# A change to a kernel

A Trainium2 kernel in raw Bass. Each change is traced through the code before it is run; then its result is given, and at the end why.

## The inputs

From the reference program:

~~~python
D_MODEL = 2048
BATCH = 1
SEQ = 256
DEPTH = 2
CTX_LEN = 256
GRID_W = 64
HEAD_DIM = 128
N_HEADS = (D_MODEL // 2) // HEAD_DIM
N_KV_HEADS = N_HEADS // 4
GQA_GROUP = N_HEADS // N_KV_HEADS
Q_WIDTH = N_HEADS * HEAD_DIM
KV_WIDTH = N_KV_HEADS * HEAD_DIM
N_FOURIER_GROUPS = 4
FOURIER_WIDTH = D_MODEL // 2
FOURIER_GROUP_DIM = FOURIER_WIDTH // N_FOURIER_GROUPS
EVEN_IN_WIDTH = FOURIER_WIDTH + Q_WIDTH + 2 * KV_WIDTH
EVEN_MIX_WIDTH = FOURIER_WIDTH + Q_WIDTH
WINDOW = 128
BLOCK = 128
ATTN_SCALE = HEAD_DIM ** -0.5
ROPE_THETA = 10000.0
ROPE_AXIS_DIM = HEAD_DIM // 2
CONV_WIDTH = 3
CONV_DIM = D_MODEL
D_FF = 4 * D_MODEL
N_MOD = 6
NORM_EPS = 1e-6
NEG_INF = -1e30
kernel_name = "hybrid_fourier_swa_shortconv_dit"
_drawn_inputs = setup_inputs
def setup_inputs(seed: int = 0) -> dict:
    key = jax.random.key(seed)
    ks = jax.random.split(key, 16)
    n_att = (DEPTH + 1) // 2
    n_conv = DEPTH // 2
    def nrm(k, shape, fan_in):
        return jax.random.normal(k, shape, jnp.float32) * fan_in ** -0.5
    return {
        "x": jax.random.normal(ks[0], (BATCH, SEQ, D_MODEL), jnp.float32),
        "c": jax.random.normal(ks[1], (BATCH, D_MODEL), jnp.float32),
        "ctx": jax.random.normal(ks[2], (BATCH, CTX_LEN, D_MODEL), jnp.float32),
        "c_ctx": jax.random.normal(ks[3], (D_MODEL,), jnp.float32),
        "w_mod": nrm(ks[4], (DEPTH, D_MODEL, N_MOD * D_MODEL), D_MODEL),
        "b_mod": 0.01 * jax.random.normal(ks[5], (DEPTH, N_MOD * D_MODEL), jnp.float32),
        "norm_gains": 1.0 + 0.01 * jax.random.normal(ks[6], (DEPTH, 4, D_MODEL), jnp.float32),
        "att_w_in": nrm(ks[7], (n_att, D_MODEL, EVEN_IN_WIDTH), D_MODEL),
        "att_sink": jax.random.normal(ks[8], (n_att, N_HEADS), jnp.float32),
        "att_w_out": nrm(ks[9], (n_att, EVEN_MIX_WIDTH, D_MODEL), EVEN_MIX_WIDTH),
        "conv_w_in": nrm(ks[10], (n_conv, D_MODEL, 3 * CONV_DIM), D_MODEL),
        "conv_w": nrm(ks[11], (n_conv, CONV_WIDTH, CONV_DIM), CONV_WIDTH),
        "conv_w_out": nrm(ks[12], (n_conv, CONV_DIM, D_MODEL), CONV_DIM),
        "mlp_w1": nrm(ks[13], (DEPTH, D_MODEL, D_FF), D_MODEL),
        "mlp_w2": nrm(ks[14], (DEPTH, D_FF, D_MODEL), D_FF),
    }
def setup_inputs(seed=0):
    import zlib
    import numpy as np
    out = dict(_drawn_inputs(seed))
    spreads = {}
    factors = {'b_mod': 2.704, 'norm_gains': 3.884, 'att_sink': 8.0}
    for name, (base, spread) in spreads.items():
        noise = np.random.default_rng([zlib.crc32(name.encode()), seed]).standard_normal(out[name].shape)
        drawn = base * np.exp(spread * noise) if base else spread * noise
        out[name] = __import__('jax').numpy.asarray(drawn.astype(out[name].dtype))
    for name, factor in factors.items():
        out[name] = (out[name] * factor).astype(out[name].dtype)
    return out
~~~

## The kernel

This version passes the check below. Parts that the changes do not touch are left out, as marked.

~~~python
from contextlib import ExitStack
import concourse.bass as bass
from concourse import mybir
F32 = mybir.dt.float32
F32R = mybir.dt.float32r
ALU = mybir.AluOpType
ACT = mybir.ActivationFunctionType
AX_X = mybir.AxisListType.X
RADD = bass.bass_isa.ReduceOp.add
P = 128
D = 2048
T = 256
KC = D // P
# ... lines 14 to 16 left out
SL = KC // CPS
# ... lines 18 to 23 left out
HALF = D // 2
UNIT = KC
START_SLABS = 4 * KC
START_F = 3 * KC
EARLY = 8
START_SLOTS = SLOTS + EARLY
PG_Q, PG_KV, PG_F, PG_WO = 0, 2, 3, 5
ATT_COLS = (1024, 1536, 2048, 0, 512)
PG_MLP = (9, 57)
PG_CONV, PG_CO = 41, 53
W_KV, W_F = 2 * SL, 3 * SL
def slab_of(pg):
    return SL * pg
UNITS = [(0, 4, 0), (0, 4, 1), (0, 3, 0), (0, 2, 0), (0, 2, 1), (0, 3, 1), (0, 5, 0),
         (1, 0, 0), (1, 0, 1), (1, 1, 0), (1, 1, 1), (1, 2, 0), (0, 5, 1), (1, 2, 1),
         (1, 3, 0), (1, 3, 1), (1, 4, 0), (1, 4, 1), (1, 5, 0), (1, 5, 1)]
# ... lines 40 to 45 stand in the diff
UNIT_AT = ((0,), (1,), (), (), (), (2,), (3,), ())
UNIT_EARLY = ((0, ((0,), (1,), (), (2,), (), (3,), (4,), ())), (5, ((0,), (1,), (), (2,), (), (3,), (4,), ())),
              (10, ((0,), (1,), (2,), (), (3,), (4,), (5,), ())), (16, ()))
def sums_before(pg):
    return 2 * pg - 1
def by_tokens(pg):
    return PG_F <= pg < PG_WO + 4 or PG_CO <= pg < PG_CO + 4 or any(
        pg0 <= pg < pg0 + 32 and (pg - pg0) % 8 >= 4 for pg0 in PG_MLP)
def copies_before(pg):
# ... lines 55 to 62 stand in the diff
    l, v, h = UNITS[u]
    return l * 6 * KC + v * KC + h * (KC // 2)
def backbone_program(nc, x_in, c_in, ctx_in, c_ctx, w_mod, b_mod, gains, att_w_in, sink, att_w_out,
                     conv_w_in, conv_w, conv_w_out, mlp_w1, mlp_w2, tables, out):
    with ExitStack() as ctx:
        def sb(name, shape, dt=F32):
            return ctx.enter_context(nc.sbuf_tensor(name, shape, dt))
        def sem(name):
            return ctx.enter_context(nc.semaphore(name))
        x = sb("x", [P, 2, D])
        u = sb("u", [P, KC, 2 * T], F32R)
        with nc.sbuf_tensor("early", [P, EARLY, 1024], F32) as early:
            pass
        h = sb("h", [P, KC, 2 * T], F32R)
        y = sb("y", [P, KC, T])
# ... lines 78 to 82 left out
        acc = sb("acc", [P, 2, HALF])
# ... lines 84 to 91 left out
        vt = sb("vt", [P, 12 * KC])
# ... lines 93 to 100 left out
        ps = ctx.enter_context(nc.psum_tensor("ps", [P, 8, 512], F32))
        ident, ones = tab[:, 0:128], tab[:, 128:256]
# ... lines 103 to 108 left out
        bT, cwT = small[:, 160:352], small[:, 352:400]
# ... lines 110 to 119 left out
        row = (red[:, :], acc[:, 1, :])
# ... lines 121 to 144 left out
        mix_used, mix_copied, first_row_ready, columns_done, gate_spread, gate_step = (sem(n) for n in (
            "mix_used", "mix_copied", "first_row_ready", "columns_done", "gate_spread", "gate_step"))
        hi_ready, lo_ready, slab_used, m_used = (sem(n) for n in ("hi_ready", "lo_ready", "slab_used", "m_used"))
# ... lines 148 to 154 left out
        acc_zeroed, unit_summed, unit_masked, unit_read, mod_ready = (sem(n) for n in (
            "acc_zeroed", "unit_summed", "unit_masked", "unit_read", "mod_ready"))
# ... lines 157 to 160 left out
        rows_landed, gs_ready, u_shifted, u_hi, u_ready, n_sums = (sem(n) for n in (
            "rows_landed", "gs_ready", "u_shifted", "u_hi", "u_ready", "n_sums"))
# ... lines 163 to 173 left out
        cv_ready, v_hi, conv_ready = sem("cv_ready"), sem("v_hi"), sem("conv_ready")
# ... lines 175 to 184 left out
        def left(slot, half):
            return ps[:, 4 * slot + 2 * half:4 * slot + 2 * half + 2, 0:T]
        def right(slot, half):
            return ps[:, 4 * slot + 2 * half:4 * slot + 2 * half + 2, T:2 * T]
        def two_tiles(bank):
            return ps[:, bank, :].rearrange("p (c t) -> p c t", c=2)
        def row_of(pg, a):
            return ps[:, 4 * (pg % 2) + a, :]
# ... lines 193 to 196 left out
        def _(sp):
            def rows(t):
                return t.rearrange("(c p) -> c p", p=P)
            stage = acc[:, 0, :]
# ... lines 201 to 209 left out
            def load_slab(w, s, src):
                if isinstance(w, int) and w < SLOTS:
# ... lines 212 to 219 left out
            def load_unit_slab(m, slot, l, k, col0):
                if not (isinstance(m, int) and m < 2):
                    sp.wait_ge(m_used, m - 1)
# ... lines 223 to 231 left out
            def stage_loads(w0, wt, row0, col0, un, n_m, l, mcol, ahead, early=False, gate_un=None):
                for i in range(4):
# ... lines 234 to 236 left out
                    load_step(w0 + SL * (i + 1), source, first_slab(un) + k0, k0, l, mcol, at if n_m else ())
# ... lines 238 to 256 left out
            def load_rows(j, half):
# ... lines 258 to 261 left out
                col = (2 + 3 * i) * D + c0
                sp.dma_start(bias_row,
                             b_mod[l, col:col + HALF].unsqueeze(0).broadcast_to([P, HALF])).then_inc(rows_landed, 16)
            def gate_rows(un):
                sp.wait_ge(mod_ready, un)
                n = GATES.index(un)
                load_rows((0, 0, 1, 2, 1, 2, 3, 3)[n], (0, 1, 0, 0, 1, 1, 0, 1)[n])
            def att_slab(w):
                i, s = divmod(w, SL)
                load_slab(w, w % SLOTS, group_slabs(wi, 0, ATT_COLS[i])(s) if i < PG_WO else out_slab(0)(s))
            def mix_pair(n):
                for i in (2 * n, 2 * n + 1):
                    if i >= SLOTS:
                        sp.wait_ge(mix_used, i - (SLOTS - 1))
                    un, k = MIX_UNITS[i // UNIT], i % UNIT
                    sp.dma_start(early[:, i % SLOTS, :], w_mod[0, k * P:(k + 1) * P, mcol(un):mcol(un) + HALF]
                                 ).then_inc(mix_landed[i % SLOTS], 16)
            def first_unit_slab(m):
                load_unit_slab(m, m % 2, 0, m % UNIT, mcol(m // UNIT))
            for w in range(SLOTS, SL):
                att_slab(w)
            sp.dma_start(tab[:, TAB_FIRST:TAB_W], tables[:, TAB_FIRST:TAB_W]).then_inc(tab_landed, 16)
            first_unit_slab(0)
            first_unit_slab(1)
            for w in range(SL, W_F + 6):
                att_slab(w)
                for m in FIRST_LOADS.get(w, ()):
                    first_unit_slab(m)
            for t in range(-1, 17):
                att_slab(W_F + t + 7)
                for m in FIRST_LOADS.get(W_F + t + 7, ()):
                    first_unit_slab(m)
                if t == -1:
# ... lines 295 to 303 stand in the diff
            gate_rows(3)
            stage_loads(slab_of(PG_WO), None, 0, 0, U_WO, 4, 0, mcol(U_WO), group_slabs(mlp_w1[0], 0, 0), True,
                        gate_un=4)
            def mlp_loads(l, u0, loop_units, ahead):
                w1, w2 = mlp_w1[l], mlp_w2[l]
                w0 = slab_of(PG_MLP[l])
                def quarter(q, un, n_m, ml, mc1, mc2, nxt, early=False, gate1=None, gate2=None):
                    stage_loads(w0 + q * 64, w1, 0, q * D, un, n_m, ml[0], mc1, group_slabs(w2, q * D, 0),
                                gate_un=gate1)
                    stage_loads(w0 + q * 64 + 32, w2, q * D, 0, un + 1, n_m, ml[1], mc2, nxt, early, gate2)
                if l == 0:
                    quarter(0, u0, 4, (0, 1), 5 * D, 0, group_slabs(w1, 0, D))
                else:
                    quarter(0, u0, 4, (1, 1), 5 * D, 5 * D + HALF, group_slabs(w1, 0, D))
                with sp.Fori(1, 3) as q:
# ... lines 319 to 326 left out
            for t in range(4):
                for j in range(3):
                    wt, col0 = ((ci, 2 * D + t * GW), (ci, t * GW), (ci, D + (t + 1) * GW) if t < 3 else (co, 0))[j]
                    un, k0 = conv_unit(3 * t + j)
                    load_step(slab_of(PG_CONV + 3 * t + j + 1), group_slabs(wt, 0, col0), first_slab(un) + k0, k0, 1,
                              mcol(un))
            stage_loads(slab_of(PG_CO), co, 0, 0, U_CO, 4, 1, mcol(U_CO), group_slabs(mlp_w1[1], 0, 0), True)
# ... lines 334 to 342 left out
        def _(pe):
            stage = acc[:, 0, :]
            pe.wait_ge(tab_landed, 16)
            pe.wait_ge(small_landed, 7 * 16)
            for n, col, dst in ((32, 0, 0), (128, 128, 32), (96, 256, 160), (96, 384, 256), (48, 512, 352)):
                last = pe.transpose(ps[:, 3, dst:dst + n], stage[0:n, col:col + 128], ident[0:n, 0:n])
            last.then_inc(small_t, 1)
            pe.matmul(ps[:, 2, 0:HEADS], ones[0:1, :], sinkr[:, :], start=True, stop=True).then_inc(sink_b, 1)
            def turn_pair(src, d0, b, bank, turned):
                for c in range(2):
                    for a in range(2):
                        k = 2 * b + c
                        last = pe.matmul(ps[:, bank, c * T + a * P:c * T + (a + 1) * P], src[:, a, k * P:(k + 1) * P],
                                         diag[:, d0 + a, :], start=True, stop=True)
                last.then_inc(turned, 1)
            def turn_rows(hv):
# ... lines 359 to 361 left out
                for c in range(8):
                    last = pe.matmul(ps[:, 5 if hv == 2 else 4, hv * 16 + 2 * c:hv * 16 + 2 * c + 2], row[hv % 2][:, c * P:(c + 1) * P],
# ... lines 364 to 383 left out
            def group_slab(pg, slot, src, s):
                for half in range(2):
                    for c in range(CPS):
                        k = s * CPS + c
                        for m in (2 * half, 2 * half + 1):
                            cols = slice(c * GW + m * P, c * GW + (m + 1) * P)
                            bank = ps[:, 4 * slot + m, :]
# ... lines 391 to 396 left out
            def first_group_slab(s):
                pe.wait_ge(lo_ready, s + 1)
                pe.wait_ge(u_ready, s + 1)
                group_slab(PG_Q, 0, u, s)
            pe.wait_ge(crs_ready, 1)
            for w in range(START_SLABS):
# ... lines 403 to 412 left out
                for n in range(2):
                    tile = 32 * ((k + 2 * n) % 4)
                    last = pe.matmul(ps[tile:tile + 32, (0, 2, 0, 6)[hv] + n, :], crs[:, k, :],
# ... lines 416 to 418 left out
                if w in PE_FIRST:
                    first_group_slab(PE_FIRST.index(w))
# ... lines 421 to 423 left out
            def group(pg, slot, src, slab_waits=None, ahead=None):
                w0 = slab_of(pg)
                for s in range(SL):
# ... lines 427 to 429 left out
                    if slab_waits is not None:
                        slab_waits(s)
                    group_slab(pg, slot, src, s)
            def token_group(pg, slot, src, slab_waits, closing=False, order=tuple(range(SL)), src2=None):
                w0 = slab_of(pg)
                def products(s, a):
                    for c in range(CPS):
                        k = order[s] * CPS + c
                        left_src = src2 if src2 is not None and k >= KC // 2 else src
                        high = left_src[:, k, a * P:(a + 1) * P]
                        low = left_src[:, k, T + a * P:T + (a + 1) * P]
                        cols = slice(c * GW, (c + 1) * GW)
                        o = ps[:, 4 * slot + a, :]
                        first, final = s == 0 and c == 0, s == SL - 1 and c == CPS - 1
                        pe.matmul(o, high, whi[:, s % SLOTS, cols], start=first, stop=False)
                        pe.matmul(o, high, wlo[:, s % SLOTS, cols], start=False, stop=False)
                        last = pe.matmul(o, low, whi[:, s % SLOTS, cols], start=False, stop=final)
                    return last
                def slab_waits_all(s):
                    pe.wait_ge(lo_ready, w0 + (s + 1))
                    if slab_waits is not None:
                        slab_waits(s)
                for s in range(SL - SLOTS if closing else SL):
                    slab_waits_all(s)
                    for a in range(2):
                        last = products(s, a)
                        if s == SL - 1 and a == 0:
                            last.then_inc(half_done, 1)
                    last.then_inc(slab_used, 1)
                if closing:
                    for s in range(SL - SLOTS, SL):
                        slab_waits_all(s)
                        last = products(s, 0)
                    last.then_inc(half_done, 1)
                    for s in range(SL - SLOTS, SL):
                        products(s, 1).then_inc(slab_used, 1)
            def group_kv():
                for s in range(SL):
                    pe.wait_ge(lo_ready, W_KV + s + 1)
                    pe.wait_ge(c_ready, s // 2 + 1)
                    for c in range(CPS):
                        k = s * CPS + c
                        for i, src in enumerate((u, h)):
                            for m in range(2):
                                cols = slice(c * GW + m * P, c * GW + (m + 1) * P)
                                o = ps[:, i, m * T:(m + 1) * T]
# ... lines 476 to 480 left out
                            for a in range(2):
                                cols = slice(c * GW + 2 * P, (c + 1) * GW)
                                o = ps[:, 2 + i, a * T:(a + 1) * T]
# ... lines 484 to 490 left out
            def as_u_comes(base):
                return lambda s: pe.wait_ge(u_ready, base + s + 1)
# ... lines 493 to 498 left out
            def fourier_slab(i):
# ... lines 500 to 503 left out
                for a in range(2):
                    o = ps[:, 4 + a, :]
# ... lines 506 to 516 left out
            def mix_slab(n):
                i, k = divmod(n, UNIT)
# ... lines 519 to 521 left out
                for half in range(2):
                    tile = 32 * ((k + 2 * half) % 4)
                    last = pe.matmul(ps[tile:tile + 32, 6 + half, :], crs[:, k, :],
# ... lines 525 to 527 left out
            def scores(un):
# ... lines 529 to 534 left out
                pe.matmul(ps[:, un % 2, :], qh[:, hd, qt * P:(qt + 1) * P], kT[:, hd // GQA, :],
                          start=True, stop=True).then_inc(s_done, 1)
            def turn_probs(un):
# ... lines 538 to 542 left out
                for kt in range(4):
                    last = pe.transpose(ps[:, 2, kt * P:(kt + 1) * P], prob[un % 2][:, kt * P:(kt + 1) * P],
                                        ident)
                last.then_inc(pt_done, 1)
            def values(hd):
# ... lines 548 to 550 left out
                for kt in range(4):
                    last = pe.matmul(ps[:, 3, (hd % 2) * T:(hd % 2 + 1) * T],
# ... lines 553 to 555 left out
            def token_dft(g):
# ... lines 557 to 561 left out
                for m in range(2):
                    for a in range(2):
                        last = pe.matmul(ps[:, 4 + m, :], fin[:, a, g * T + m * P:g * T + (m + 1) * P], dft[:, a, :],
                                         start=(a == 0), stop=(a == 1))
                    last.then_inc(fa_done, 1)
            def channel_dft(g):
# ... lines 568 to 572 left out
                for m in range(2):
                    for i in range(4):
                        trig, kc = divmod(i, 2)
                        last = pe.matmul(ps[:, g % 2, m * T:(m + 1) * T],
# ... lines 577 to 579 left out
            def unit_columns(un):
                src, pick = ((acc[:, 0, :], ones[:, 0:2]), (acc[:, 1, :], ones[:, 0:2]), (mix_row[0], sel))[un]
                for c in range(KC // 2):
                    last = pe.matmul(ps[:, 2, 16 * un + 2 * c:16 * un + 2 * c + 2], src[:, c * P:(c + 1) * P],
                                     pick, start=True, stop=True)
                if un == 2:
                    last.then_inc(columns_done, 1)
            for t in range(24):
                if t < 2 * SL:
                    fourier_slab(t)
                else:
                    stage_dft, g = DFT_ORDER[t - 2 * SL]
                    (channel_dft if stage_dft else token_dft)(g)
                if 0 <= t - 4 < 2 * HEADS:
                    turn_probs(t - 4)
                if 0 <= t - 2 < 2 * HEADS:
                    scores(t - 2)
                if t >= 7 and t % 2 and t // 2 - 3 < HEADS:
                    values(t // 2 - 3)
                for n in mix_slabs(t):
# ... lines 600 to 605 stand in the diff
                    unit_columns(t - 21)
            def spread_gate(i, bank):
                pe.wait_ge(first_row_ready, 1)
                for n in range(2):
# ... lines 610 to 615 stand in the diff
                if s == 1:
                    pe.wait_ge(mod_ready, 3)
                    spread_gate(0, 2)
                if s >= SL // 2:
                    pe.wait_ge(f_ready, s - SL // 2 + 1)
                if s == SL // 2 + 1:
                    pe.wait_ge(mix_copied, 3)
                    spread_gate(1, 6)
# ... lines 624 to 630 stand in the diff
                    for c in range(2):
                        k = 2 * b + c
                        last = pe.matmul(ps[:, turn_bank(slot, b), c * T + a * P:c * T + (a + 1) * P],
                                         x[:, a, k * P:(k + 1) * P], diag[:, a, :], start=True, stop=True)
                    if a:
                        last.then_inc(u_t, 1)
                def turn(b):
                    if b % 2 == 0:
                        pe.wait_ge(x_step, 8 * j + b + 2)
                    if b >= 4:
                        pe.wait_ge(u_shifted, 8 * (j + 1) + b - 3)
                    turn_pair(x, 0, b, turn_bank(slot, b), u_t)
                def ahead(s):
                    if s == 0:
                        for a in range(2):
# ... lines 646 to 650 left out
                    elif s < SL - 2:
                        turn(s + 2)
                return ahead
            def mlp_groups(l):
                pg0, n0 = PG_MLP[l], 32 * l
                def quarter(q, opened=False):
# ... lines 657 to 660 left out
                        group(q * 8 + (pg0 + i), (pg0 + i) % 2, u, as_u_comes((8, 24)[l]) if start else None,
                              turns(2 * l, (pg0 + 1) % 2) if start else None)
                    for i in range(4):
                        pe.wait_ge(sum_done, q * 16 + sums_before(pg0 + 4 + i - 1))
                        token_group(q * 8 + (pg0 + 4 + i), (pg0 + i) % 2, h, lambda s: pe.wait_ge(h_ready, q * 8 + (n0 + s + 1)),
                                    closing=(i == 3 and isinstance(q, int) and q == 3))
                quarter(0, opened=True)
                with pe.Fori(1, 3) as q:
                    quarter(q)
                quarter(3)
            mlp_groups(0)
            for i in range(12):
                if i:
                    pe.wait_ge(sum_done, sums_before(PG_CONV + i - 1))
                group(PG_CONV + i, (PG_CONV + i) % 2, u, None if i else as_u_comes(16),
# ... lines 676 to 682 stand in the diff
            def hi(w, s):
                act.wait_ge(w_landed[s], w * 4 + (16 - 4 * s))
                if not (isinstance(w, int) and w < SLOTS):
                    act.wait_ge(slab_used, w - (SLOTS - 1))
                act.activation(whi[:, s, :], raw[:, s, :], ACT.Copy).then_inc(hi_ready, 1)
            def step(w, evict=None, after=None, closing=False):
                for s in range(2 if closing else SL):
                    if s == 3 and evict:
                        evict()
                    hi(w + s, s % SLOTS)
                    if s == 3 and after:
                        after()
                if closing:
                    if evict:
# ... lines 697 to 708 left out
            def copy_row(hv):
                act.wait_ge(start_used, UNIT * (hv + 1))
# ... lines 711 to 715 left out
                act.activation(row[hv % 2].rearrange("p (m n) -> p m n", m=2), ps[:, bank:bank + 2, :],
# ... lines 717 to 792 left out
            def probabilities(un):
# ... lines 794 to 798 left out
                act.activation(prob[un % 2], ps[:, un % 2, :], ACT.Exp, bias=sm[:, 1, un:un + 1], scale=SCALE,
# ... lines 800 to 804 left out
            def probs_turned(un):
# ... lines 806 to 809 left out
                act.activation(probT[hd % 2][:, :, qt * P:(qt + 1) * P],
                               ps[:, 2, :].rearrange("p (k q) -> p k q", k=4), ACT.Copy).then_inc(pt_copied, 1)
            def token_transformed(g):
                if g >= 2:
                    act.wait_ge(fb_done, g - 1)
                for m in range(2):
                    act.wait_ge(fa_done, 2 * g + m + 1)
                    for trig, sign in ((0, 1.0), (1, -1.0)):
                        act.activation(ucs[g % 2][m][:, trig * T:(trig + 1) * T], ps[:, 4 + m, trig * T:(trig + 1) * T],
# ... lines 819 to 822 left out
            def o_high(hd):
                act.wait_ge(pv_done, hd + 1)
                act.activation(h[:, 8 + hd, 0:T], ps[:, 3, (hd % 2) * T:(hd % 2 + 1) * T], ACT.Copy).then_inc(o_hi, 1)
            def copy_mix_row(i):
                act.wait_ge(mix_used, UNIT * (i + 1))
                act.activation(mix_row[i].rearrange("p (m n) -> p m n", m=2), ps[:, 6:8, :],
                               ACT.Copy).then_inc(mix_copied, 1)
            for t in range(25):
                if t in MIX_COPIES:
                    copy_mix_row(MIX_COPIES.index(t))
# ... lines 833 to 930 left out
            for s in range(SLOTS, SL):
                hi(slab_of(PG_WO) + s, s % SLOTS)
            out_stage(0, PG_WO, slab_of(PG_MLP[0]))
# ... lines 934 to 949 left out
            out_stage(2, PG_CO, slab_of(PG_MLP[1]))
# ... lines 951 to 953 left out
        def _(dve):
# ... lines 955 to 957 left out
            def unit_slab(m, parity, un, k, acc_i):
                src = mraw[:, parity, :]
                dve.wait_ge(m_landed[parity], m * 8 + (16 - 8 * parity))
                dve.wait_ge(acc_zeroed, un - (POOL_FIRST - 1))
                if not (isinstance(m, int) and m == 0):
                    dve.wait_ge(m_used, m)
                a = acc[:, acc_i, :]
                dve.scalar_tensor_tensor(out=a, in0=src, scalar=cs[:, bass.ds(k, 1)], in1=a,
                                         op0=ALU.mult, op1=ALU.add).then_inc(m_used, 1)
            def first_unit_slab(m):
                un, k = divmod(m, UNIT)
                a, src = acc[:, un, :], mraw[:, m % 2, :]
                dve.wait_ge(m_landed[m % 2], 16 * (m // 2 + 1))
                if m:
                    dve.wait_ge(m_used, m)
                if k == 0:
                    dve.tensor_scalar(a, src, cs[:, k:k + 1], None, ALU.mult).then_inc(m_used, 1)
                else:
                    dve.scalar_tensor_tensor(out=a, in0=src, scalar=cs[:, k:k + 1], in1=a,
                                             op0=ALU.mult, op1=ALU.add).then_inc(m_used, 1)
# ... lines 978 to 980 left out
            def step(w, units, take=None, after=None, closing=False):
                for s in range(2 if closing else SL):
# ... lines 983 to 985 left out
                    units(s)
                    if s == 3 and after:
                        after()
                if closing:
                    if take:
                        take()
                    if after:
                        after()
            def stage_units(un, n_m, i, parity, early=False):
                k0, at = UNIT_EARLY[i] if early else (4 * i, UNIT_AT)
                def f(s):
                    if n_m and s < len(at):
                        unit_slabs(first_slab(un) + k0, un, k0, at[s], parity)
                return f
# ... lines 1000 to 1006 stand in the diff
                                  ALU.mult).then_inc(unit_masked, 1)
# ... lines 1008 to 1014 stand in the diff
                n = GATES.index(un)
                j, half = ((0, 0), (0, 1), (1, 0), (2, 0), (1, 1), (2, 1), (3, 0), (3, 1))[n]
                g = gate[j][:, half * HALF:(half + 1) * HALF]
                b = bias_row
                dve.wait_ge(rows_landed, 32 * (n + 1))
                dve.wait_ge(mod_ready, un)
                if n < 2:
                    dve.wait_ge(gate_spread, n + 1)
                    b2 = b.rearrange("p (m n) -> p m n", m=2)
# ... lines 1024 to 1035 stand in the diff
            dve.memset(crs, 0.0).then_inc(crs_zero, 1)
            dve.wait_ge(small_t, 1)
            dve.tensor_copy(small[:, :], ps[:, 3, 0:400]).then_inc(small_copied, 1)
            dve.wait_ge(sink_b, 1)
            dve.tensor_copy(nsink[:, 0, :], ps[:, 2, 0:HEADS])
            dve.tensor_scalar(nsink[:, 1, :], ps[:, 2, 0:HEADS], -1.0, None, ALU.mult).then_inc(sink_copied, 1)
            dve.wait_ge(silu_exp, 1)
            dve.tensor_scalar(sg[:, :], sg[:, :], 1.0, None, ALU.add).then_inc(silu_step, 1)
            dve.wait_ge(silu_step, 1)
            dve.reciprocal(sg[:, :], sg[:, :]).then_inc(silu_step, 1)
            dve.wait_ge(silu_step, 2)
            dve.wait_ge(small_copied, 1)
            dve.tensor_tensor(cs[:, :], cT, sg[:, :], ALU.mult).then_inc(silu_step, 1)
            def reciprocal_root(n, dst, src):
                dve.wait_ge(sd_ready, n)
# ... lines 1051 to 1059 left out
            def mixer_vector(what, col, c0, n):
                turned = ps[:, 5 if what and not c0 else 4, 32 * what + 2 * c0:32 * what + 2 * (c0 + n)].rearrange("p (c r) -> p c r", r=2)
                bias = bT[:, col + c0:col + c0 + n].unsqueeze(2).broadcast_to([P, n, 2])
                dve.tensor_tensor(pairs(modc[:, what, 2 * c0:2 * (c0 + n)]), turned, bias, ALU.add).then_inc(modc_step, 1)
            def shift_pair(n, gs, shift, dst, src):
                b = n % PAIRS
                for c in range(2):
                    k = 2 * b + c
                    last = dve.tensor_scalar(dst[:, c, :], src[:, c, :], gs[:, k], shift[:, k], ALU.mult, ALU.add)
                last.then_inc(u_shifted, 1)
            def pair_low(n, src):
                b = n % PAIRS
                dve.wait_ge(u_hi, n + 1)
                dve.tensor_tensor(u[:, 2 * b:2 * b + 2, T:2 * T], src, u[:, 2 * b:2 * b + 2, 0:T],
                                  ALU.subtract).then_inc(u_ready, 1)
# ... lines 1075 to 1090 left out
            dve.scalar_tensor_tensor(out=pairs(modc[:, 0, :]), in0=pairs(modc[:, 0, :]), scalar=1.0,
                                     in1=both(gT[:, 0:KC]), op0=ALU.add, op1=ALU.mult).then_inc(modc_step, 1)
# ... lines 1093 to 1117 left out
            def add_halves(pg, slot, half, dst):
                dve.wait_ge(b_copied, copies_before(pg) + half + 1)
                dve.tensor_tensor(dst, left(slot, half), tmp[half][:, :, :], ALU.add).then_inc(sum_done, 1)
            def rope(r, dst):
# ... lines 1122 to 1128 left out
                dve.tensor_tensor(dst, qs[r % 2], qsw[r % 2], ALU.add).then_inc(rope_done, 1)
            def query_group(i):
                for s in range(SL):
# ... lines 1132 to 1134 left out
                                dve.wait_ge(rope_done, half + 1)
                            add_halves(i, i % 2, half, qs[half])
                    lo(SL * (i + 1) + s, s % SLOTS)
                    for m in FIRST_SLABS[i][s]:
                        first_unit_slab(m)
                    if s in (2, 4):
                        context_low(2 * i + s // 2 - 1)
                    if s == 5:
                        rope(2 * i, qh[:, 4 * i:4 * i + 2, :])
                    if s == 6:
                        rope(2 * i + 1, qh[:, 4 * i + 2:4 * i + 4, :])
            dve.wait_ge(u_ready, 8)
            dve.wait_ge(tab_landed, 32)
            for i in range(2):
                query_group(i)
# ... lines 1150 to 1157 stand in the diff
            rope(4, kT[:, :, 0:T])
            dve.tensor_scalar(first_row, ones, sel[:, 0:1], None, ALU.mult).then_inc(first_row_ready, 1)
            def row_max(un):
                hd, qt = divmod(un, 2)
                dve.wait_ge(s_done, un + 1)
                far = ps[:, un % 2, (1 - qt) * P:(2 - qt) * P]
                dve.tensor_tensor(far, far, masks[qt], ALU.add).then_inc(masked, 1)
                dve.wait_ge(masked, un + 1)
                dve.tensor_reduce(sm[:, 0, un:un + 1], ps[:, un % 2, :], AX_X, ALU.max).then_inc(max_ready, 1)
                dve.wait_ge(max_ready, un + 1)
                dve.tensor_scalar(sm[:, 1, un:un + 1], sm[:, 0, un:un + 1], -SCALE, nsink[:, 1, hd:hd + 1],
                                  ALU.mult, ALU.min).then_inc(negm_ready, 1)
            def denominator(un):
                dve.wait_ge(p_ready, un + 1)
                col = slice(un, un + 1)
                dve.tensor_tensor(sm[:, 4, col], sm[:, 3, col], sm[:, 2, col], ALU.add).then_inc(den_ready, 1)
                dve.wait_ge(den_ready, un + 1)
                dve.reciprocal(sm[:, 4, col], sm[:, 4, col]).then_inc(rden_ready, 1)
            def o_low(hd):
                dve.wait_ge(o_hi, hd + 1)
                dve.tensor_tensor(h[:, 8 + hd, T:2 * T], ps[:, 3, (hd % 2) * T:(hd % 2 + 1) * T], h[:, 8 + hd, 0:T],
# ... lines 1179 to 1183 left out
            def take_fourier(i):
                pg = PG_F + i
                for a in range(2):
# ... lines 1187 to 1190 left out
                    dve.tensor_copy(fin[:, a, i * GW:(i + 1) * GW], ps[:, 4 + a, :]).then_inc(sum_done, 1)
            def finish_first():
                dve.wait_ge(columns_done, 1)
                for un in range(3):
                    col = unit_col(un)
                    dve.tensor_tensor(vt[:, col:col + KC // 2],
                                      ps[:, 2, 16 * un:16 * un + 16].rearrange("p (c w) -> p c w", w=2)[:, :, 0],
                                      bT[:, col:col + KC // 2], ALU.add).then_inc(mod_ready, 1)
            for t in range(25):
                if t in (SL, 2 * SL):
                    take_fourier(t // SL - 1)
                if 0 <= t - 3 < 2 * HEADS:
                    row_max(t - 3)
                if t <= 16:
# ... lines 1205 to 1212 stand in the diff
                    fourier_low(DFT_ORDER[t - 2 * SL][1])
            finish_first()
            def gate_units(j):
                return ((3, 4), (6, 12), (11, 13), (18, 19))[j]
            def take_row(pg, i, a):
                if a == 0:
                    dve.wait_ge(half_done, halves_before(pg) + 1)
                else:
                    dve.wait_ge(slab_used, slab_of(pg) + SL)
                dve.tensor_tensor(whole[a], row_of(pg, a), yt[:, a, i * GW:(i + 1) * GW], ALU.add).then_inc(sum_done, 1)
            def gate_row(j, pg, i, a):
                cols = slice(i * GW, (i + 1) * GW)
                n = 8 * j + 2 * i + a
                dve.wait_ge(mod_ready, gate_units(j)[i // 2] + 1)
# ... lines 1227 to 1261 left out
            def x_piece(j, g, a):
                cols = slice(g * GW, (g + 1) * GW)
                dve.scalar_tensor_tensor(out=x[:, a, cols], in0=yt[:, a, cols], scalar=r_y[:, a:a + 1],
                                         in1=x[:, a, cols], op0=ALU.mult, op1=ALU.add).then_inc(x_step, 1)
            def row_norm(j, a):
                col = slice(a, a + 1)
                n, r = 2 + 4 * j + (2 * a if j < 3 else a), r_y[:, col]
                dve.wait_ge(ysq_ready, 8 * j + a + 7)
                dve.tensor_reduce(yy2[:, col], yy[:, 4 * a:4 * a + 4], AX_X, ALU.add).then_inc(sums_ready, 1)
                if j < 3:
                    dve.wait_ge(zsq_ready, 8 * j + a + 7)
                    dve.wait_ge(xz_ready, 8 * j + a + 7)
                    dve.tensor_reduce(st[:, 26:30].rearrange("p (n a) -> p n a", a=2)[:, :, a],
                                      st[:, 8:24].rearrange("p (n a i) -> p n a i", n=2, a=2)[:, :, a, :], AX_X,
                                      ALU.add).then_inc(n_sums, 1)
                dve.wait_ge(yg_ready, 8 * j + a + 7)
                reciprocal_root(n + 1, r, sd_y[:, col])
# ... lines 1279 to 1283 left out
                dve.tensor_scalar(part[:, col], zz2[:, col], r, xz2[:, col], ALU.mult, ALU.add).then_inc(n_step, 1)
                dve.wait_ge(n_step, 4 * j + 2 * a + 1)
                dve.tensor_scalar(n_x[:, col], part[:, col], r, n_x[:, col], ALU.mult, ALU.add).then_inc(n_step, 1)
                x_piece(j, 0, a)
                reciprocal_root(n + 2, r_x[:, col], sd_x[:, col])
                dve.tensor_scalar(diag[:, a, :], ident, r_x[:, col], None, ALU.mult).then_inc(diag_ready, 1)
            for s in range(SLOTS, SL):
                lo(slab_of(PG_WO) + s, s % SLOTS)
            def out_units(un):
                return lambda i: stage_units(un, 4, i, un % 2, True)
            last_stage(0, PG_WO, out_units(U_WO), slab_of(PG_MLP[0]), False, ((3,), (4,), (), (5,)))
            def boundary(j, scale, gain, shift, w0):
                for a in range(2):
                    x_piece(j, 1, a)
                dve.wait_ge(mod_ready, MOD_NEEDED[j])
                dve.scalar_tensor_tensor(out=der[:, :], in0=vt[:, scale:scale + KC], scalar=1.0,
                                         in1=gT[:, gain:gain + KC], op0=ALU.add, op1=ALU.mult).then_inc(gs_ready, 1)
                dve.wait_ge(gs_ready, j + 1)
                gs, sh = der[:, :].unsqueeze(2), vt[:, shift:shift + KC].unsqueeze(2)
                slot = (w0 // SL + 1) % 2
                n0 = 8 * (j + 1)
                def shifted(b):
                    dve.wait_ge(u_t, 8 * j + b + 1)
                    if b >= 2:
                        dve.wait_ge(u_ready, n0 + b - 1)
# ... lines 1309 to 1322 left out
            def mlp(l, u0, loop_units):
                pg0, n0 = PG_MLP[l], 32 * l
                def take_h(q, i):
                    def f():
                        for half in range(2):
                            n = q * 8 + (n0 + 2 * i + half)
                            dve.wait_ge(b_copied, q * 8 + (copies_before(pg0 + i) + half + 1))
                            dve.tensor_tensor(tsum[half], left((pg0 + i) % 2, half), tmp[half][:, :, :],
                                              ALU.add).then_inc(sum_done, 1)
                        for half in range(2):
                            n = q * 8 + (n0 + 2 * i + half)
                            dve.wait_ge(sum_done, q * 16 + (sums_before(pg0 + i) + half + 1))
                            if not (isinstance(n, int) and n < 2):
# ... lines 1336 to 1349 left out
                def take_y(q, i, first=False):
                    def f():
                        pg = pg0 + 4 + i
                        cols = slice(i * GW, (i + 1) * GW)
                        for a in range(2):
# ... lines 1355 to 1360 left out
                            else:
                                dve.wait_ge(sum_done, q * 16 + (sums_before(pg) + a - 8))
                                dve.tensor_tensor(yt[:, a, cols], row_of(pg, a), yt[:, a, cols],
                                                  ALU.add).then_inc(sum_done, 1)
# ... lines 1365 to 1374 left out
                with dve.Fori(1, 3) as q:
                    un, col = q * 2 + u0, q * KC + (unit_col(8) - KC)
                    w1_steps(q, un, loop_units)
                    if loop_units:
                        finish_unit(un - 1, col - 8, q * 2 + (masks_before(7) - 2))
                    w2_steps(q, un + 1, loop_units)
                    if loop_units:
                        finish_unit(un, col, q * 2 + (masks_before(8) - 2))
# ... lines 1383 to 1392 left out
            dve.wait_ge(u_ready, 24)
# ... lines 1394 to 1412 left out
            def convolve(t):
                def f():
                    dve.wait_ge(z_ready, 2 * t + 2)
                    for step_i, tap in enumerate((1, 0, 2)):
                        for m in range(4):
                            z = zpad[:, m, tap:tap + T]
                            col = tap * KC + 4 * t + m
                            w_tap = cwT[:, col:col + 1]
                            if tap == 1:
                                last = dve.tensor_scalar(cy[:, m, :], z, w_tap, None, ALU.mult)
                            else:
                                last = dve.scalar_tensor_tensor(out=cy[:, m, :], in0=z, scalar=w_tap,
                                                                in1=cy[:, m, :], op0=ALU.mult, op1=ALU.add)
# ... lines 1426 to 1438 left out
            def low_v(t):
                def f():
                    for half in range(2):
# ... lines 1442 to 1444 left out
                        dve.tensor_tensor(h[:, c:c + 2, T:2 * T], cgc[:, 2 * half:2 * half + 2, :],
                                          h[:, c:c + 2, 0:T], ALU.subtract).then_inc(conv_ready, 1)
                return f
            for t in range(4):
                for j in range(3):
                    un, k0 = conv_unit(3 * t + j)
                    def units(s):
                        unit_slabs(first_slab(un) + k0, un, k0, UNIT_AT[s], un % 2)
                    step(slab_of(PG_CONV + 3 * t + j + 1), units, (take_gc(t), take_z(t), take_v(t))[j],
                         (None, convolve(t), low_v(t))[j])
                    if (3 * t + j) % 4 == 1:
                        finish(un - 1)
            last_stage(2, PG_CO, out_units(U_CO), slab_of(PG_MLP[1]), False, ((), (16,), (), (17,)))
            boundary(2, L1 + 4 * KC, G1 + 2 * KC, L1 + 3 * KC, slab_of(PG_MLP[1]))
            mlp(1, U_MLP1, 0)
        @block.gpsimd
        def _(pool):
            pool.wait_ge(columns_done, 1)
# ... lines 1463 to 1481 stand in the diff
PE_TURN_CTX, PE_TURN_X, PE_TURN_ROWS = 8, 20, 1
PE_FIRST = (54, 56, 58, 60)
def conv_unit(i):
    return 14 + i // 4, 4 * (i % 4)
MOD_NEEDED = (6, 11, 18)
def shape_tables():
    import numpy as np
    f = np.float32
    t = np.zeros((P, TAB_W), f)
    t[:, 0:128] = np.eye(P)
    t[:, 128:256] = 1
    tok = np.arange(T)
    inv_freq = f(10000.0) ** (-np.arange(0, 64, 2, dtype=f) / f(64))
    for p in range(P):
# ... lines 1496 to 1527 left out
~~~

## The check

Each version is built for the chip and then run in the instruction-level simulator with its race detector on. The run must end, and the outputs must be finite and agree with the reference within bounds. A version can fail by a data race, a semaphore race, a deadlock, NaN or inf, wrong values, a read of memory that it has not written, or a refusal by the build. The simulator fills memory that was never written with NaN and refuses most reads of bytes that still belong to an earlier tile. The race detector takes semaphore waits and drains, with what follows from them, as order. Queue order serves between TensorE's matmuls and transposes, except in the row-tile case below; on another engine it does not order a compute instruction's write after an earlier compute instruction's read, whatever the distance. It also counts as data races, when nothing orders them, two engines on one PSUM bank and 32-partition quadrant, reads included; two matmuls from different row tiles of one tiling mode into one bank and quadrant; and two Pool instructions in which different Q7 cores both read or both write the same 16 partitions, the cores being counted from each operand's start partition. A wait on an engine's compute instruction covers its earlier compute instructions. Most reads of SBUF or PSUM bytes last written under another tensor's name are refused, padding included.

## Change 1, to the kernel above

~~~diff
--- before.py
+++ after.py
@@ -40,6 +40,7 @@
 MIX_UNITS = (2, 3, 4)
 DVE_FIRST = 2
 POOL_FIRST = 5
+COLUMN_UNITS = (5, 17)
 GATES = (3, 4, 6, 11, 12, 13, 18, 19)
 U_WO, U_MLP0, U_CO, U_MLP1 = 5, 6, 17, 18
 PAIRS = KC // 2
@@ -55,8 +56,12 @@
     return 2 * sum(1 for g in range(pg) if g != PG_KV and not by_tokens(g))
 def halves_before(pg):
     return pg - (pg > PG_KV)
+def pooled_before(un):
+    if isinstance(un, int):
+        return un - POOL_FIRST - sum(1 for c in COLUMN_UNITS if c < un)
+    return un - (POOL_FIRST + 1)
 def masks_before(un):
-    return un - POOL_FIRST - sum(1 for g in GATES if POOL_FIRST <= g < un)
+    return pooled_before(un) - sum(1 for g in GATES if POOL_FIRST <= g < un)
 def first_slab(un):
     return (un - len(MIX_UNITS)) * UNIT
 def unit_col(u):
@@ -295,9 +300,11 @@
                     sp.wait_ge(slab_used, W_KV + SL)
                 if t != 1:
                     mix_pair(t if t > 0 else t + 1)
-                if 0 <= t < 14:
-                    first_unit_slab(t + 18)
+                if t >= 0:
+                    first_unit_slab(t + 13)
             for t in range(17, 24):
+                if t < 19:
+                    first_unit_slab(t + 13)
                 mix_pair(t)
             sp.wait_ge(o_ready, HEADS)
             sp.wait_ge(f_ready, FG)
@@ -600,6 +607,8 @@
                     mix_slab(n)
                 if t == 21:
                     pe.wait_ge(pt_copied, 2 * HEADS)
+                    pe.wait_ge(m_used, UNIT)
+                if t == 22:
                     pe.wait_ge(m_used, DVE_FIRST * UNIT)
                     pe.wait_ge(mix_copied, 1)
                 if t >= 21:
@@ -610,6 +619,13 @@
                     last = pe.matmul(ps[:, bank + n, :], first_row, mix_row[1 + i][:, n * 512:(n + 1) * 512],
                                      start=True, stop=True)
                 last.then_inc(gate_spread, 1)
+            def sum_columns(un):
+                pe.wait_ge(m_used, first_slab(un) + UNIT)
+                pe.wait_ge(mod_ready, un)
+                for c in range(KC // 2):
+                    last = pe.matmul(ps[:, 6, 2 * c:2 * c + 2], acc[:, un % 2, c * P:(c + 1) * P], ones[:, 0:2],
+                                     start=True, stop=True)
+                last.then_inc(columns_done, 1)
             def out_waits(s):
                 if s == 0:
                     pe.wait_ge(o_ready, HEADS)
@@ -624,7 +640,8 @@
             for i in range(4):
                 if i >= 2:
                     pe.wait_ge(sum_done, sums_before(PG_WO + i - 1))
-                token_group(PG_WO + i, (PG_WO + i) % 2, u, None if i else out_waits, closing=(i == 3),
+                token_group(PG_WO + i, (PG_WO + i) % 2, u,
+                            (out_waits, None, None, lambda s: sum_columns(U_WO) if s == 4 else None)[i], closing=(i == 3),
                             order=OUT_ORDER, src2=h)
             def turns(j, slot):
                 def turn_half(b, a):
@@ -676,7 +693,11 @@
                       None if i else turns(1, (PG_CONV + 1) % 2))
             for i in range(4):
                 pe.wait_ge(sum_done, sums_before(PG_CO + i - 1))
-                token_group(PG_CO + i, (PG_CO + i) % 2, h, lambda s: pe.wait_ge(conv_ready, s + 1), closing=(i == 3))
+                def slab_waits(s):
+                    pe.wait_ge(conv_ready, s + 1)
+                    if i == 3 and s == 4:
+                        sum_columns(U_CO)
+                token_group(PG_CO + i, (PG_CO + i) % 2, h, slab_waits, closing=(i == 3))
             mlp_groups(1)
         @block.scalar
         def _(act):
@@ -1000,7 +1021,7 @@
             def no_units(s):
                 return None
             def finish_unit(un, col, masks=None):
-                dve.wait_ge(unit_summed, un - (POOL_FIRST - 1))
+                dve.wait_ge(unit_summed, pooled_before(un) + 1)
                 dve.wait_ge(mod_ready, un)
                 blocks = red[:, :].rearrange("p (c f) -> p c f", f=P)
                 dve.tensor_tensor(blocks, blocks, ident.unsqueeze(1).broadcast_to([P, KC // 2, P]),
@@ -1008,7 +1029,7 @@
                 dve.wait_ge(unit_masked, (masks_before(un) if masks is None else masks) + 1)
                 dve.tensor_reduce(t8[:, :], blocks, AX_X,
                                   ALU.add).then_inc(unit_read, 1)
-                dve.wait_ge(unit_read, un - (POOL_FIRST - 1))
+                dve.wait_ge(unit_read, pooled_before(un) + 1)
                 dve.tensor_tensor(vt[:, bass.ds(col, KC // 2)], t8[:, :], bT[:, bass.ds(col, KC // 2)],
                                   ALU.add).then_inc(mod_ready, 1)
             def finish_gate(un):
@@ -1024,12 +1045,19 @@
                     dve.tensor_tensor(b2, ps[:, (2, 6)[n]:(2, 6)[n] + 2, :], b2, ALU.add).then_inc(gate_step, 1)
                     dve.wait_ge(gate_step, n + 1)
                 else:
-                    dve.wait_ge(unit_summed, un - (POOL_FIRST - 1))
+                    dve.wait_ge(unit_summed, pooled_before(un) + 1)
                     dve.tensor_tensor(b, red[:, :], b, ALU.add).then_inc(unit_read, 1)
-                    dve.wait_ge(unit_read, un - (POOL_FIRST - 1))
+                    dve.wait_ge(unit_read, pooled_before(un) + 1)
                 dve.tensor_tensor(g, g, b, ALU.mult).then_inc(mod_ready, 1)
             def finish(un):
-                if un in GATES:
+                if un in COLUMN_UNITS:
+                    dve.wait_ge(columns_done, 2 + COLUMN_UNITS.index(un))
+                    dve.wait_ge(mod_ready, un)
+                    col = unit_col(un)
+                    dve.tensor_tensor(vt[:, col:col + KC // 2],
+                                      ps[:, 6, 0:KC].rearrange("p (c w) -> p c w", w=2)[:, :, 0],
+                                      bT[:, col:col + KC // 2], ALU.add).then_inc(mod_ready, 1)
+                elif un in GATES:
                     finish_gate(un)
                 else:
                     finish_unit(un, unit_col(un))
@@ -1150,8 +1178,6 @@
             for s in range(3):
                 lo(W_F + s, s)
                 first_unit_slab(8 + s)
-            for m in range(11, UNIT):
-                first_unit_slab(m)
             dve.wait_ge(slab_used, W_KV + SL)
             dve.wait_ge(rope_done, 3)
             dve.tensor_copy(qs[0], two_tiles(0)).then_inc(sum_done, 1)
@@ -1205,8 +1231,8 @@
                     lo(W_F + 3 + t, (3 + t) % SLOTS)
                 if 0 <= t - 3 < 2 * HEADS:
                     denominator(t - 3)
-                if t < UNIT:
-                    first_unit_slab(UNIT + t)
+                if t < 21:
+                    first_unit_slab(11 + t)
                 if t >= 8 and t % 2 == 0 and t // 2 - 4 < HEADS:
                     o_low(t // 2 - 4)
                 if 0 <= t - 2 * SL < 2 * FG and DFT_ORDER[t - 2 * SL][0]:
@@ -1463,19 +1489,25 @@
             pool.memset(acc[:, 1, :], 0.0).then_inc(acc_zeroed, 1)
             pool.memset(acc[:, 0, :], 0.0).then_inc(acc_zeroed, 1)
             for un in range(POOL_FIRST, len(UNITS)):
+                if un in COLUMN_UNITS:
+                    pool.wait_ge(columns_done, 2 + COLUMN_UNITS.index(un))
+                    pool.memset(acc[:, un % 2, :], 0.0).then_inc(acc_zeroed, 1)
+                    continue
                 pool.wait_ge(m_used, first_slab(un) + UNIT)
-                if un > POOL_FIRST:
-                    pool.wait_ge(unit_read, un - POOL_FIRST)
+                if un == 13:
+                    pool.wait_ge(u_ready, 24)
+                if pooled_before(un):
+                    pool.wait_ge(unit_read, pooled_before(un))
                 pool.partition_all_reduce(red[:, :], acc[:, un % 2, :], P, RADD).then_inc(unit_summed, 1)
                 if un + 2 < len(UNITS):
-                    pool.wait_ge(unit_summed, un - (POOL_FIRST - 1))
+                    pool.wait_ge(unit_summed, pooled_before(un) + 1)
                     pool.memset(acc[:, un % 2, :], 0.0).then_inc(acc_zeroed, 1)
 OUT_ORDER = tuple((s + SL // 2) % SL for s in range(SL))
 DFT_ORDER = ((0, 0), (0, 1), (1, 0), (0, 2), (1, 1), (0, 3), (1, 2), (1, 3))
 MIX_COPIES = (10, 18, 24)
 FIRST_SLABS = (((), (), (), (), (0,), (), (), (1,)), ((2,), (3,), (4,), (5,), (6,), (), (), (7,)))
 FIRST_LOADS = {16: (2,), 19: (3,), 20: (4,), 21: (5,), 22: (6,), 23: (7,), 24: (8,), 27: (9,), 28: (10,), 29: (11,),
-               30: (12, 13, 14, 15, 16, 17)}
+               30: (12,)}
 def mix_slabs(t):
     return range(2 * (t - 2), 2 * (t - 1)) if 2 <= t < 22 else range(4 * t - 48, 4 * t - 44) if t >= 22 else ()
 LOAD_CTX, LOAD_X = 3, 5
~~~

### Trace

1. Hunks in order.
 - `COLUMN_UNITS = (5, 17)`: new constant.
 - `pooled_before`, `masks_before`: counts for unit_summed, unit_read, unit_masked.
 - SP loop: `first_unit_slab(t + 13)` for t = 0..18 (mraw, m_landed, m_used).
 - PE t = 21/22: the m_used wait is split.
 - PE `sum_columns`: reads acc[:, un % 2], writes bank 6 columns 0..15, increments columns_done.
 - PE `token_group` for PG_WO+3 and PG_CO+3: `sum_columns` is called at s == 4.
 - DVE `finish_unit`, `finish_gate`: wait values changed.
 - DVE `finish`: column branch, PSUM bank 6 into vt, increments mod_ready.
 - DVE: slabs 11..15 moved out of the block before the loop, and `first_unit_slab(11 + t)` for t < 21.
 - Pool: column branch, u_ready wait at un == 13, unit_read counts.
 - `FIRST_LOADS[30]` becomes `(12,)`.

2. Constants. Raw slots give `w_landed[s] >= w*4 + (16 - 4*s)`, so SLOTS = 4. W_F + 3 + t with `t <= 16` ends five 8-slab groups after W_F + 3, so SL = 8 and CPS = 2; GW = 512. `first_slab(5)` = 32 and `first_slab(17)` = 224.

3. Is every first slab loaded and consumed once? SP: FIRST_LOADS reaches 11 at w = 29. At t = -1, W_F+t+7 = 30 loads 12. Then t = 0..16 load 13..29, and t = 17, 18 load 30, 31. DVE: 0..7 in FIRST_SLABS, 8..10 in the s loop, 11..31 in t = 0..20. Both cover 0..31 in order.

4. Can SP and DVE block each other? SP at t waits m_used >= 12 + t for slab 13+t, met by DVE trip t (slab 11+t). That slab was loaded in SP trip t-2. DVE trip t needs `lo(W_F + 3 + t)`, loaded in SP trip t-4. PE trip t uses mix pair t-2, loaded by SP trip t-2. At t = 17 SP first waits m_used 29 (DVE trip 17) before mix_pair(17), wanted by PE at t = 19. DVE trip 17 needs scores of unit 14, issued by PE at t = 16, which need mix pairs up to 14. At t = 18 DVE needs scores(15) at PE t = 17 and the channel transform at PE t = 18, whose pair 16 is already issued. No cycle.

5. Slabs 12..17 formerly held SP up to m_used 16 before mix pairs. Did that order early's writes over h? The wait `sp.wait_ge(slab_used, W_KV + SL)` remains; it covers PE's reads of h in `group_kv`, which themselves follow the context writes. Closed by that line.

6. PE t = 21: `m_used >= UNIT` covers slabs 0..15 in acc[:, 0], the only part of acc that unit_columns(0) reads. Bank 2 is free after `pt_copied, 2 * HEADS`. At t = 22 `m_used >= 32` covers acc[:, 1]; mix_copied 1 precedes the mix_row[0] read at t = 23. DVE reads bank 2 only after columns_done 1, incremented by unit 2. DVE delivers slab 31 in trip 20, whose channel-transform dependency is PE t = 20. It holds.

7. `sum_columns(5)` in PG_WO+3 = group 8, slot 0: the running accumulations are in banks 0 and 1, so `start=True` in bank 6 clears no bits of theirs. Operands are fp32 acc and fp32 ones, output 128 partitions by 2. The eight starts clear bits but not data, as the Trainium skill's PSUM page states; nothing accumulates afterwards, so all 16 columns survive.

8. Is it called once? `closing` makes the first loop s = 0..3, and the closing loop calls `slab_waits_all` for s = 4..7. One call at s = 4.

9. Does PE deadlock there? It wants m_used 48 and mod_ready 5. UNIT_EARLY places 5 + 5 + 6 slabs in steps i = 0, 1, 2; the last is at s = 6 of step 2, which prepares group 8. Slabs 4..6 of group 8 overwrite slots of slabs 0..2, whose slab_used increments precede the PE wait. Slab 7 needs slab 3, also done. The eviction at s == 3 concerns group 7. mod_ready 5 comes from finish(4) listed for i = 1, which needs gate_spread 2, issued in group 5 at s = 5. The wait is met.

10. Who else touches bank 6? spread_gate(1, 6) wrote banks 6 and 7; DVE read them in finish(4), and `pe.wait_ge(mod_ready, un)` with un = 5 follows that read. Next writer: group 9, slot 1, after `as_u_comes(8)`. Its u_ready 9 follows boundary 0, which waits mod_ready 6, hence the DVE read in finish(5). turns uses slot (9+1) % 2 = 0. The definition of `turn_bank` is left out; the slot argument names the half the running group does not use.

11. Unit 17: group 56, slot 0, banks 0 and 1. `m_used >= 240` arrives in the same step position; mod_ready 17 comes from finish(16) at i = 1. The last conv group in banks 4..7 is 51; its takes precede finish(16) on DVE, and the PE sum_done waits also pass it. Next use is group 57, after `as_u_comes(24)`, so u_ready 25, which needs boundary 2 and MOD_NEEDED 18. The late-bound `i` in `slab_waits` is read within its own trip.

12. columns_done: 1 from unit 2, then 2 and 3; only PE increments it. DVE and Pool wait 2 and 3 by COLUMN_UNITS.index. The DVE column branch has one PSUM input and bT in SBUF, fp32, the same shape as finish_first.

13. Pool column branch: memset acc[:, 1] follows columns_done 2, after PE's read, and PE's read followed DVE's writes by m_used. acc_zeroed: initial 2, unit 5 gives 3, wanted by unit 7 (7 - 4 = 3). Unit 6 gives 4. Unit 17 gives 15, wanted by unit 19. No shift in the count.

14. Counts on red. pooled_before(6) = 0, (7) = 1, (16) = 10, (18) = 13 - 2 = 11, (19) = 12. Pool reduces 6..16 (11 units), 18, 19. So unit_summed is pooled_before + 1 each time. For a register `un` the form un - 6 serves the loop units 7..10: 1..4, correct. Unit 6 skips the unit_read wait since nothing has read red as a sum; red's start use as row[0] ended before mod vectors, u and m_used 64, and PE's read of red as mix_row[0] in unit_columns(2) ended before columns_done 1, which Pool waits for first.

15. unit_masked: masks_before(7) = 1 - 1 = 0; (8) = 1. Loop q = 1: 2 + (0 - 2) = 0, then 2 + (1 - 2) = 1; q = 2: 2, 3. masks_before(14) = 8 - 4 = 4, after 7, 8, 9, 10. (16) = 10 - 4 = 6. Right.

16. Pool at un == 13 waits u_ready 24. Does anything before boundary 1 want unit 13? MOD_NEEDED[1] = 11 and gate_units(1) = (6, 12). finish(13) is at conv i = 1 through `finish(un - 1)`, un = 14. Unit 14 needs acc_zeroed 10, from unit 12's memset. Unit 15 needs 11, after boundary 1. No cycle; u_ready only grows, on DVE.

17. Weighing. Each new count agrees and each new wait is met. The riskiest access is PE's bank 6 write with DVE's read of it, closed by `pe.wait_ge(mod_ready, un)` before and by the u_ready wait behind MOD_NEEDED after. Hidden lines with counts on unit_read remain a small risk. The forecast is that the version passes.

Verdict before the run: it passes the check (chance of passing: 88 in 100).

### Result

The version passed the check. It also gave the right result on a Trainium2 chip.

## Why change 1 passed

A near version deadlocked:

~~~text
DeadlockException: Deadlock detected!
simulate(): machine quiescent with 12 timeline(s) still parked — deadlock:
  Core 0: ACT waits for PE, PE waits for DVE, DVE waits for ACT.
  The program has branches, so an instruction said to be still to come may never run.
  Core 0: ACT is stuck at I-14316 (Activation, kernel.py:708): slab_used (Sem134) is 66 and must be >= 67. PE I-4991 (Matmult, kernel.py:453) would add 1, but comes 20 instructions after I-4971, where PE is stuck; 517 more instructions would add to it.
[cut]
~~~

From that version to this one:

~~~diff
--- before.py
+++ after.py
@@ -642,5 +642,5 @@
                     pe.wait_ge(sum_done, sums_before(PG_WO + i - 1))
                 token_group(PG_WO + i, (PG_WO + i) % 2, u,
-                            (out_waits, None, None, lambda s: sum_columns(U_WO) if s == 2 else None)[i], closing=(i == 3),
+                            (out_waits, None, None, lambda s: sum_columns(U_WO) if s == 4 else None)[i], closing=(i == 3),
                             order=OUT_ORDER, src2=h)
             def turns(j, slot):
@@ -696,5 +696,5 @@
                 def slab_waits(s):
                     pe.wait_ge(conv_ready, s + 1)
-                    if i == 3 and s == 2:
+                    if i == 3 and s == 4:
                         sum_columns(U_CO)
                 token_group(PG_CO + i, (PG_CO + i) % 2, h, slab_waits, closing=(i == 3))
~~~

The change adds a wait inside a running group: `sum_columns(U_WO)` makes PE wait for `m_used` 48 in group 8, before that slab's products. Unit 5's last slab is issued by DVE at `s == 6` of step 2, through `UNIT_EARLY` entry `(10, ((0,), (1,), (2,), (), (3,), (4,), (5,), ()))`. That is the step preparing slab 64 + 6 = 70. ACT's `hi` for slab 70 waits `slab_used` >= 70 - (SLOTS - 1) = 67.

In the near version the call stood at `s == 2`. PE had used only slabs 64 and 65, so `slab_used` was 66, exactly the message's "is 66 and must be >= 67". The message gives the cycle: ACT waits for PE, PE for DVE, DVE for ACT. PE's own wait is cut off; it is likely the one for `m_used` 48, with DVE's next unit slab behind the low half of slab 70.

`if s == 4` prevents this. In the closing group the first loop runs s = 0 to 3 and each trip ends in `last.then_inc(slab_used, 1)`, so `slab_used` is 68 when PE waits. Slab 70 needs 67 and slab 71 needs 68, so all four slots can be refilled. The rule comes from the code's slot waits; the run confirms it. The near version also deadlocks on these waits before any later group; nothing after it was run.

The trace in hindsight. The forecast was right. Step 9 decided it: slabs 4 to 6 of group 8 reuse the slots of slabs 0 to 2, whose `slab_used` increments precede PE's wait; 68 against 67 needed.

Step 2 is false in "ends five 8-slab groups after W_F + 3": W_F + 19 = 43, which is 16 slabs after W_F + 3 = 27. Step 4 is false in "PE trip t uses mix pair t-2, loaded by SP trip t-2": pairs 0 and 1 load in trips -1 and 0, and PE trips 22 and 23 take two pairs each. Its "need mix pairs up to 14" is one pair too many: in PE trip 16 `scores(t - 2)` stands before that trip's mix slabs, so pairs up to 13 are enough.

Left-out lines lie under step 5 (`early` over `h`), step 9 (group 7's eviction) and step 10 (`turn_bank`). The pass settles these for the simulator's check, as well as the step 17 doubt about `unit_read`.

To carry over. When a wait is added inside a group that consumes slabs from a ring of slots, find the slab being prepared when the awaited work is issued, subtract one less than the number of slots (`SLOTS - 1`), and check that the waiting engine has already released that many slabs.
